# Order of transposes, value matmuls and normalisation in the window-attention part of the step plan

A Trainium2 kernel in raw Bass, reviewed for correctness before it was run.

## The reference

~~~python
import math
import jax
import jax.numpy as jnp
from jax import lax
import numpy as np
D_MODEL = 1024
BATCH = 1
SEQ = 256
DEPTH = 1
DEC_BATCH = 1
DEC_SEQ = 1024
PAST_LEN = 128
HEAD_DIM = 64
A_HEADS = 8
A_KV_HEADS = 2
A_GROUP = A_HEADS // A_KV_HEADS
B_HEADS = 8
B_KV_HEADS = 2
B_GROUP = B_HEADS // B_KV_HEADS
A_WIDTH = A_HEADS * HEAD_DIM
B_WIDTH = B_HEADS * HEAD_DIM
KV_A_WIDTH = A_KV_HEADS * HEAD_DIM
KV_B_WIDTH = B_KV_HEADS * HEAD_DIM
Q_BLOCK = 128
WINDOW = 128
GRID_W = 64
ROPE_THETA = 10000.0
AXIS_DIM = HEAD_DIM // 2
N_BUCKETS = 32
MAX_DISTANCE = 128
N_EXPERTS = 16
CAPACITY_FACTOR = 2
D_FF = 2048
N_MOD = 6
EPS = 1e-6
NEG_INF = -1e30
SPLIT_POINTS = (
    A_WIDTH,
    A_WIDTH + KV_A_WIDTH,
    A_WIDTH + 2 * KV_A_WIDTH,
    A_WIDTH + 2 * KV_A_WIDTH + B_WIDTH,
    A_WIDTH + 2 * KV_A_WIDTH + B_WIDTH + KV_B_WIDTH,
    A_WIDTH + 2 * KV_A_WIDTH + B_WIDTH + 2 * KV_B_WIDTH,
    A_WIDTH + 2 * KV_A_WIDTH + B_WIDTH + 2 * KV_B_WIDTH + D_MODEL,
)
IN_COLS = A_WIDTH + 2 * KV_A_WIDTH + B_WIDTH + 2 * KV_B_WIDTH + 2 * D_MODEL
kernel_name = "hybrid_bidir_encoder_ec_moe"
def rms_norm(x, g):
    xf = x.astype(jnp.float32)
    y = xf * lax.rsqrt(jnp.mean(xf * xf, axis=-1, keepdims=True) + EPS)
    return (y * g.astype(jnp.float32)).astype(x.dtype)
def axial_angles(n_tokens):
    rows = n_tokens // GRID_W
    row_pos = jnp.repeat(jnp.arange(rows, dtype=jnp.float32), GRID_W)
    col_pos = jnp.tile(jnp.arange(GRID_W, dtype=jnp.float32), rows)
    inv_freq = ROPE_THETA ** (-jnp.arange(0, AXIS_DIM, 2, dtype=jnp.float32) / AXIS_DIM)
    return row_pos[:, None] * inv_freq, col_pos[:, None] * inv_freq
def rotate_axis(x, ang):
    xf = x.astype(jnp.float32)
    x1, x2 = jnp.split(xf, 2, axis=-1)
    cos = jnp.cos(ang)[None, :, None, :]
    sin = jnp.sin(ang)[None, :, None, :]
    return jnp.concatenate([x1 * cos - x2 * sin, x2 * cos + x1 * sin], axis=-1).astype(x.dtype)
def axial_rope(x, ang_r, ang_c):
    return jnp.concatenate([rotate_axis(x[..., :AXIS_DIM], ang_r),
                            rotate_axis(x[..., AXIS_DIM:], ang_c)], axis=-1)
def t5_bucket(rel):
    half = N_BUCKETS // 2
    max_exact = half // 2
    base = (rel > 0).astype(jnp.int32) * half
    n = jnp.abs(rel)
    large = max_exact + (jnp.log(jnp.maximum(n, 1).astype(jnp.float32) / max_exact)
                         / math.log(MAX_DISTANCE / max_exact) * (half - max_exact)).astype(jnp.int32)
    large = jnp.minimum(large, half - 1)
    return base + jnp.where(n < max_exact, n, large)
def global_attention(q, k, v):
    b, s = q.shape[0], q.shape[1]
    nb = s // Q_BLOCK
    qb = q.reshape(b, nb, Q_BLOCK, A_KV_HEADS, A_GROUP, HEAD_DIM).transpose(1, 0, 2, 3, 4, 5)
    def one_block(qi):
        logits = jnp.einsum('bqkgd,bskd->bkgqs', qi, k, preferred_element_type=jnp.float32)
        p = jax.nn.softmax(logits, axis=-1)
        return jnp.einsum('bkgqs,bskd->bqkgd', p.astype(v.dtype), v)
    o = lax.map(one_block, qb)
    return o.transpose(1, 0, 2, 3, 4, 5).reshape(b, s, A_WIDTH)
def window_attention(q, k, v, rel_bias, sink):
    b, s = q.shape[0], q.shape[1]
    nb = s // Q_BLOCK
    nside = WINDOW // Q_BLOCK
    span = Q_BLOCK + 2 * WINDOW
    pad = ((0, 0), (WINDOW, WINDOW), (0, 0), (0, 0))
    kblk = jnp.pad(k, pad).reshape(b, nb + 2 * nside, Q_BLOCK, B_KV_HEADS, HEAD_DIM)
    vblk = jnp.pad(v, pad).reshape(b, nb + 2 * nside, Q_BLOCK, B_KV_HEADS, HEAD_DIM)
    kw = jnp.concatenate([kblk[:, j:j + nb] for j in range(2 * nside + 1)], axis=2)
    vw = jnp.concatenate([vblk[:, j:j + nb] for j in range(2 * nside + 1)], axis=2)
    qb = q.reshape(b, nb, Q_BLOCK, B_KV_HEADS, B_GROUP, HEAD_DIM)
    logits = jnp.einsum('bnqkgd,bnskd->bnkgqs', qb, kw, preferred_element_type=jnp.float32)
    qpos = jnp.arange(Q_BLOCK)
    spos = jnp.arange(span)
    rel = spos[None, :] - WINDOW - qpos[:, None]
    band = jnp.abs(rel) <= WINDOW
    kabs = jnp.arange(nb)[:, None] * Q_BLOCK - WINDOW + spos[None, :]
    inside = (kabs >= 0) & (kabs < s)
    mask = band[None, :, :] & inside[:, None, :]
    bias = rel_bias.astype(jnp.float32)[t5_bucket(rel)]
    bias = bias.transpose(2, 0, 1).reshape(B_KV_HEADS, B_GROUP, Q_BLOCK, span)
    logits = jnp.where(mask[None, :, None, None], logits + bias, NEG_INF)
    sink_l = sink.astype(jnp.float32).reshape(B_KV_HEADS, B_GROUP)[:, :, None, None]
    m = jnp.maximum(jnp.max(logits, axis=-1, keepdims=True), sink_l)
    p = jnp.exp(logits - m)
    p = p / (jnp.sum(p, axis=-1, keepdims=True) + jnp.exp(sink_l - m))
    o = jnp.einsum('bnkgqs,bnskd->bnqkgd', p.astype(v.dtype), vw)
    return o.reshape(b, s, B_WIDTH)
def expert_choice_moe(h, w_router, w_e_gate, w_e_up, w_e_down):
    b, s, d = h.shape
    n = b * s
    cap = CAPACITY_FACTOR * n // N_EXPERTS
    t = h.reshape(n, d)
    aff = jax.nn.softmax(jnp.einsum('nd,de->ne', t, w_router, preferred_element_type=jnp.float32), axis=-1)
    g, idx = lax.top_k(aff.T, cap)
    xe = t[idx]
    hid = jax.nn.silu(jnp.einsum('ecd,edf->ecf', xe, w_e_gate)) * jnp.einsum('ecd,edf->ecf', xe, w_e_up)
    ye = jnp.einsum('ecf,efd->ecd', hid, w_e_down) * g[..., None].astype(h.dtype)
    out = jnp.zeros((n, d), ye.dtype).at[idx.reshape(-1)].add(ye.reshape(-1, d))
    return out.reshape(b, s, d)
def encoder_layer(x, c, ang_r, ang_c, w_ada, b_ada, norm1_g, w_in, q_norm_g, k_norm_g, sink,
                  w_branch_a, w_branch_b, w_out, norm2_g, w_router, w_e_gate, w_e_up, w_e_down, rel_bias):
    b, s = x.shape[0], x.shape[1]
    mod = (jax.nn.silu(c) @ w_ada + b_ada)[:, None, :]
    sh1, sc1, gt1, sh2, sc2, gt2 = jnp.split(mod, N_MOD, axis=-1)
    h = rms_norm(x, norm1_g) * (1 + sc1) + sh1
    qa, ka, va, qb, kb, vb, ga, gb = jnp.split(h @ w_in, SPLIT_POINTS, axis=-1)
    qa = axial_rope(rms_norm(qa.reshape(b, s, A_HEADS, HEAD_DIM), q_norm_g), ang_r, ang_c) * (HEAD_DIM ** -0.5)
    ka = axial_rope(rms_norm(ka.reshape(b, s, A_KV_HEADS, HEAD_DIM), k_norm_g), ang_r, ang_c)
    oa = global_attention(qa, ka, va.reshape(b, s, A_KV_HEADS, HEAD_DIM)) @ w_branch_a
    ob = window_attention(qb.reshape(b, s, B_HEADS, HEAD_DIM) * (HEAD_DIM ** -0.5),
                          kb.reshape(b, s, B_KV_HEADS, HEAD_DIM),
                          vb.reshape(b, s, B_KV_HEADS, HEAD_DIM), rel_bias, sink) @ w_branch_b
    merged = jax.nn.sigmoid(ga) * oa + jax.nn.sigmoid(gb) * ob
    x = x + gt1 * (merged @ w_out)
    h2 = rms_norm(x, norm2_g) * (1 + sc2) + sh2
    x = x + gt2 * expert_choice_moe(h2, w_router, w_e_gate, w_e_up, w_e_down)
    return x
def setup_inputs(seed: int = 0) -> dict:
    key = jax.random.key(seed)
    ks = jax.random.split(key, 24)
    def nrm(k, shape, scale):
        return jax.random.normal(k, shape, jnp.float32) * scale
    def gain(k, shape):
        return 1.0 + 0.02 * jax.random.normal(k, shape, jnp.float32)
    return {
        "x_prompt": nrm(ks[0], (BATCH, SEQ, D_MODEL), 1.0),
        "x_sample": nrm(ks[1], (DEC_BATCH, DEC_SEQ, D_MODEL), 1.0),
        "c_prompt": nrm(ks[2], (BATCH, D_MODEL), 1.0),
        "c_sample": nrm(ks[3], (DEC_BATCH, D_MODEL), 1.0),
        "w_ada": nrm(ks[4], (DEPTH, D_MODEL, N_MOD * D_MODEL), 0.5 * D_MODEL ** -0.5),
        "b_ada": nrm(ks[5], (DEPTH, N_MOD * D_MODEL), 0.01),
        "norm1_g": gain(ks[6], (DEPTH, D_MODEL)),
        "w_in": nrm(ks[7], (DEPTH, D_MODEL, IN_COLS), D_MODEL ** -0.5),
        "q_norm_g": gain(ks[8], (DEPTH, HEAD_DIM)),
        "k_norm_g": gain(ks[9], (DEPTH, HEAD_DIM)),
        "sink": nrm(ks[10], (DEPTH, B_HEADS), 0.5),
        "w_branch_a": nrm(ks[11], (DEPTH, A_WIDTH, D_MODEL), A_WIDTH ** -0.5),
        "w_branch_b": nrm(ks[12], (DEPTH, B_WIDTH, D_MODEL), B_WIDTH ** -0.5),
        "w_out": nrm(ks[13], (DEPTH, D_MODEL, D_MODEL), D_MODEL ** -0.5),
        "norm2_g": gain(ks[14], (DEPTH, D_MODEL)),
        "w_router": nrm(ks[15], (DEPTH, D_MODEL, N_EXPERTS), D_MODEL ** -0.5),
        "w_e_gate": nrm(ks[16], (DEPTH, N_EXPERTS, D_MODEL, D_FF), D_MODEL ** -0.5),
        "w_e_up": nrm(ks[17], (DEPTH, N_EXPERTS, D_MODEL, D_FF), D_MODEL ** -0.5),
        "w_e_down": nrm(ks[18], (DEPTH, N_EXPERTS, D_FF, D_MODEL), D_FF ** -0.5),
        "rel_bias": nrm(ks[19], (N_BUCKETS, B_HEADS), 0.5),
        "norm_f_g": gain(ks[20], (D_MODEL,)),
    }
def reference(x_prompt, x_sample, c_prompt, c_sample, w_ada, b_ada, norm1_g, w_in, q_norm_g, k_norm_g,
              sink, w_branch_a, w_branch_b, w_out, norm2_g, w_router, w_e_gate, w_e_up, w_e_down,
              rel_bias, norm_f_g):
    def trunk(x, c):
        ang_r, ang_c = axial_angles(x.shape[1])
        for l in range(DEPTH):
            x = encoder_layer(x, c, ang_r, ang_c, w_ada[l], b_ada[l], norm1_g[l], w_in[l], q_norm_g[l],
                              k_norm_g[l], sink[l], w_branch_a[l], w_branch_b[l], w_out[l], norm2_g[l],
                              w_router[l], w_e_gate[l], w_e_up[l], w_e_down[l], rel_bias)
        return rms_norm(x, norm_f_g)
    y_prompt = trunk(x_prompt, c_prompt)
    y_sample = trunk(x_sample, c_sample)
    return (y_prompt, y_sample)
_drawn_inputs = setup_inputs
def setup_inputs(seed=0):
    import zlib
    import numpy as np
    out = dict(_drawn_inputs(seed))
    spreads = {}
    factors = {'b_ada': 8.0,
     'norm1_g': 8.0,
     'q_norm_g': 8.0,
     'k_norm_g': 8.0,
     'sink': 8.0,
     'norm2_g': 8.0,
     'rel_bias': 5.213,
     'norm_f_g': 2.952}
    for name, (base, spread) in spreads.items():
        noise = np.random.default_rng([zlib.crc32(name.encode()), seed]).standard_normal(out[name].shape)
        drawn = base * np.exp(spread * noise) if base else spread * noise
        out[name] = jnp.asarray(drawn.astype(out[name].dtype))
    for name, factor in factors.items():
        out[name] = (out[name] * factor).astype(out[name].dtype)
    return out
~~~

## The kernel before

This version passed the check below.

Parts that the change does not touch are left out, as marked.

~~~python
from contextlib import ExitStack
import numpy as np
import concourse.bass as bass
from concourse import mybir
F32 = mybir.dt.float32
BF16 = mybir.dt.bfloat16
U32 = mybir.dt.uint32
ALU = mybir.AluOpType
ACT = mybir.ActivationFunctionType
AX = mybir.AxisListType
P = 128
D = 1024
KD = D // P
SEQ, DEC = 256, 1024
TOK = SEQ + DEC
NT = TOK // P
PT_TILES = SEQ // P
HD = 64
NPAIR = 4
QKV = 1536
WIN = 128
N_BUCKETS, MAX_DISTANCE = 32, 128
GRID_W, THETA = 64, 10000.0
NE = 16
CAP_S, CAP_P = 2 * DEC // NE, 2 * SEQ // NE
SLOTS = CAP_S + CAP_P
FF = 2048
KF = FF // P
EPS = 1e-6
NEG = -1e30
RELW = 511
CH = 4096
def rope_tables():
    t = np.arange(DEC)
    inv = (THETA ** (-np.arange(0, 32, 2, dtype=np.float32) / np.float32(32))).astype(np.float32)
    row = (t // GRID_W).astype(np.float32)[:, None] * inv
    col = (t % GRID_W).astype(np.float32)[:, None] * inv
    c = np.concatenate([np.cos(row), np.cos(row), np.cos(col), np.cos(col)], 1).astype(np.float32)
    s = np.concatenate([-np.sin(row), np.sin(row), -np.sin(col), np.sin(col)], 1).astype(np.float32)
    return tuple(np.ascontiguousarray(x.reshape(8, P, HD).transpose(1, 0, 2)) for x in (c, s))
def bucket_onehot():
    rel = np.arange(RELW) - 255
    half = N_BUCKETS // 2
    exact = half // 2
    n = np.abs(rel)
    large = exact + (np.log(np.maximum(n, 1).astype(np.float32) / np.float32(exact))
                     / np.float32(np.log(MAX_DISTANCE / exact)) * np.float32(half - exact)).astype(np.int32)
    b = (rel > 0) * half + np.where(n < exact, n, np.minimum(large, half - 1))
    m = np.zeros((33, RELW), np.float32)
    m[b, np.arange(RELW)] = 1.0
    m[:, n > WIN] = 0.0
    m[32, n > WIN] = 1.0
    return m
def group_of(t):
    return 0 if t < PT_TILES else 1
def tile_at(p):
    return (p + PT_TILES) % NT
def attention_items():
    items = []
    for br in (0, 1):
        for lo, hi in ((0, PT_TILES), (PT_TILES, NT)):
            for qt in range(lo, hi):
                kts = list(range(lo, hi)) if br == 0 else list(range(max(lo, qt - 1), min(hi, qt + 2)))
                items += [(br, j, qt, kts) for j in range(NPAIR)]
    return items
def n_parts(item):
    return 2 * -(-len(item[3]) // 4)
def plan_steps(items):
    s = [("vec",)] + [("br", h) for h in range(8)]
    s += [("XP", 0), ("XP", 1), ("AR", 0), ("AR", 1), ("AC", 0), ("AR", 2), ("AC", 1), ("AR", 3), ("AC", 2),
          ("AC", 3), ("A1",), ("X", 0), ("X", 1), ("HL", 1), ("HL", 0), ("WQ", 0), ("WQ", 1), ("tab",), ("WQ", 2), ("XP", 2)]
    for t in range(NT):
        if t:
            s.append(("N", t - 1))
            if t + 1 < NT:
                s += [("X", t + 1), ("HL", t + 1)]
            if t + 2 < NT:
                s.append(("XP", t + 2))
            s.append(("Q", t - 1))
        s.append(("G", t))
    c, s_ac, t, pv, normed = 4, 4, 0, 0, set()
    first_b = next(i for i, x in enumerate(items) if x[0] == 1)
    wide = [len(x[3]) > 4 for x in items]
    def values():
        r = [("OT", pv // NPAIR)] if pv % NPAIR == NPAIR - 1 else []
        return r + [("PV", pv)]
    for i in range(first_b):
        if i == 0:
            s.append(("NA", NT - 1))
        lag = 1 if wide[i] else 2
        while t < i - lag and t < len(items):
            s += [("T", t, n) for n in range(2)] + [("TE", t, n) for n in range(2)]
            t += 1
            if pv < t - 1:
                s += values()
                pv += 1
        parts = []
        if t <= i - lag:
            parts = [("T", t, n) for n in range(n_parts(items[t]))]
            t += 1
        copies = [("TE",) + x[1:] for x in parts]
        if i >= 4 and i % NPAIR == 0:
            s.append(("RB", i // NPAIR - 1))
        early = 2 if len(parts) == 4 else 0
        s += parts[:early] + copies[:early]
        s += [("S", i), ("MX", i)]
        if i in (1, 3):
            s.append(("NB" if i == 1 else "NC", NT - 1))
        if i == 5:
            s.append(("Q", NT - 1))
        if s_ac < c and i % 2 == 0:
            s.append(("AC", s_ac))
            s_ac += 1
        s += parts[early:3]
        s += copies[early:3] if early else copies
        v = values() if pv <= (t - 2 if parts else t - 1) else []
        s.append(("EX", i))
        if v:
            s += v
            pv += 1
        s += parts[3:] + (copies[3:] if early else [])
        for g in range(pv // NPAIR):
            if g not in normed:
                s.append(("NM", g))
                normed.add(g)
        if i >= first_b - 6 and i % 2 == 0 and c < 12:
            s.append(("AR", c))
            c += 1
    def turned(i):
        r = []
        for n in range(n_parts(items[i])):
            r += [("T", i, n), ("TE", i, n)]
        return r
    for i in range(first_b, len(items) + 4, 2):
        if i == first_b:
            s.append(("Z",))
            s += [("T", t, 0), ("T", t, 1), ("TE", t, 0), ("TE", t, 1)]
        if i % NPAIR == 0 and i <= len(items):
            s.append(("RB", i // NPAIR - 1))
        if i < len(items):
            s += [("S", i), ("MX", i), ("S", i + 1), ("MX", i + 1)]
        if s_ac < c:
            s.append(("AC", s_ac))
            s_ac += 1
        if i == first_b:
            s += [("T", t, 2), ("TE", t, 2), ("T", t, 3), ("TE", t, 3)]
            t += 1
        if i < len(items):
            s += [("EX", i), ("EX", i + 1)]
        if i <= first_b + 2:
            s += values()
            pv += 1
        else:
            s += [("PV", i - 4), ("PV", i - 3)]
            pv = i - 2
        for g in range(pv // NPAIR):
            if g not in normed:
                s.append(("NM", g))
                normed.add(g)
        for k in (i - 2, i - 1):
            if first_b <= k < len(items):
                s += turned(k)
                t = k + 1
        if i % NPAIR == 0 and first_b < i <= len(items):
            s.append(("OT", i // NPAIR - 1))
        if i < len(items) and c < 12:
            s.append(("AR", c))
            c += 1
        if i == len(items):
            s.append(("WS", 0))
    assert t == len(items) and pv == len(items) and len(normed) == len(items) // NPAIR and s_ac == 12
    for m in range(KD):
        s.append(("M", m, 0))
        if m + 1 < KD:
            s.append(("WS", m + 1))
        if m == 1:
            s.append(("A2",))
        if m == KD - 1:
            s += [("WO", 0), ("WO", 1)]
        s.append(("M", m, 1))
    ns = NT - PT_TILES
    for p in range(ns):
        s.append(("O", p))
        if p == 0:
            for n in range(2):
                s += [("GD", n), ("GT", n)]
        if p >= 1:
            s.append(("X2", p - 1))
        if p >= 2:
            s.append(("RT", p - 2))
        if p >= 3:
            s.append(("AT", p - 3))
        s.append(("XO", p))
        if p == 2:
            s.append(("WS", KD + 1))
    s.append(("WS", KD + 2))
    tail = {(0, 1): [("X2", ns - 1)], (1, 0): [("RT", ns - 2), ("AT", ns - 3)], (1, 1): [("RT", ns - 1), ("AT", ns - 2), ("GD", 2)],
            (2, 0): [("AT", ns - 1), ("GD", 3)], (2, 1): [("GT", 2), ("GD", 4)], (3, 0): [("GT", 3), ("GD", 5)],
            (3, 1): [("GT", 4), ("GD", 6)], (4, 0): [("GT", 5), ("GD", 7)], (4, 1): [("GT", 6)], (5, 0): [("GT", 7)]}
    r = 0
    for m in range(KD):
        for b in range(2):
            s.append(("M2", m, b))
            s += tail.get((m, b), [])
        if m + 3 < KD:
            s.append(("WS", KD + m + 3))
        for _ in range((0, 0, 2, 3, 3, 3, 3, 2)[m]):
            s.append(("KR", r))
            r += 1
    assert r == CAP_S // 8
    s += [("FH", 0), ("FH", 1), ("FL", 0), ("O", ns), ("KM",), ("IS",), ("FH", 2), ("FH", 3), ("FL", 1), ("FL", 2), ("XO", ns),
          ("FL", 3), ("OL", 0), ("OL", 1), ("XS",), ("FH", 4), ("FH", 5), ("X2", ns), ("XH",), ("OL", 2), ("RT", ns),
          ("OL", 3), ("XO", ns + 1), ("AT", ns), ("X2", ns + 1), ("VL", 4), ("FH", 6), ("RT", ns + 1), ("AT", ns + 1), ("FH", 7)]
    s += [("SF", 0), ("FL", 5), ("K", 0), ("I",), ("SF", 1), ("SF", 2), ("XP1",), ("SF", 3)]
    return s
def t_jobs(step, items):
    k = step[0]
    if k in ("X", "X2"):
        return [(step, 0), (step, 1)]
    if k == "Q":
        return [(step, n) for n in range(3)]
    if k in ("vec", "br", "AR", "AC", "GT", "AT", "T", "OT"):
        return [(step, 0)]
    if k in ("IS", "I"):
        return [(step, n) for n in range(2 if k == "IS" else 3)]
    return []
def encoder(nc, x_p, x_s, c_p, c_s, w_ada, b_ada, n1g, w_in, qg, kg, sink, w_ba, w_bb, w_out, n2g, w_router,
            w_gate, w_up, w_down, rel_bias, nfg, rope_c, rope_s, onehot, y_p, y_s):
    items = attention_items()
    NI = len(items)
    steps = plan_steps(items)
    jobs = [j for s in steps for j in t_jobs(s, items)]
    job_at = {j: n for n, j in enumerate(jobs)}
    x_d = [x_p[0], x_s[0]]
    y_d = [y_p[0], y_s[0]]
    ada_v = w_ada[0].rearrange("(k p) n -> p k n", p=P)
    win_v = w_in[0].rearrange("(k p) n -> p k n", p=P)
    wout_v = w_out[0].rearrange("(k p) n -> p k n", p=P)
    wbr_v = [w[0].rearrange("(v j p) n -> v p j n", v=2, j=NPAIR) for w in (w_ba, w_bb)]
    acc_d = [nc.dram_tensor("acc_prompt", [SEQ, D], F32).ap(), nc.dram_tensor("acc_sample", [DEC, D], F32).ap()]
    xn_d = [nc.dram_tensor("xn_prompt", [SEQ, D], F32).ap(), nc.dram_tensor("xn_sample", [DEC, D], F32).ap()]
    brow_d = nc.dram_tensor("bias_rows", [P * 8 * RELW + 8], F32)
    def token_rows(d, t):
        g = group_of(t)
        r = (t - (PT_TILES if g else 0)) * P
        return d[g][r:r + P, :]
    with ExitStack() as ctx:
        def sb(name, shape, dt=F32):
            return ctx.enter_context(nc.sbuf_tensor(name, shape, dt))
        def sem(name):
            return ctx.enter_context(nc.semaphore(name))
        arena = sb("arena", [P, 50816])
        def at(o, *dims):
            n = int(np.prod(dims))
            v = arena[:, o:o + n]
            if len(dims) == 2:
                v = v.rearrange("p (a b) -> p a b", a=dims[0])
            if len(dims) == 3:
                v = v.rearrange("p (a b c) -> p a b c", a=dims[0], b=dims[1])
            if len(dims) == 4:
                v = v.rearrange("p (a b c d) -> p a b c d", a=dims[0], b=dims[1], c=dims[2])
            return v
        def half_words(o, *dims):
            v = arena[:, o:o + int(np.prod(dims)) // 2].bitcast(BF16)
            if len(dims) == 2:
                return v.rearrange("p (a b) -> p a b", a=dims[0])
            return v.rearrange("p (a b c) -> p a b c", a=dims[0], b=dims[1])
        hT = at(26112, 2, KD, P)
        qT = half_words(10240, NT, 2 * NPAIR, 2 * P)
        kT = half_words(20480, 2, 2, TOK)
        V = at(23552, 2, NT, P)
        R3, R4 = 28160, 40448
        RH = 29184
        ada_slot = {c: o for c, o in enumerate([0, 4096, 10240, 14336])}
        ada_slot.update({c: RH + CH * (c % 2) for c in range(4, 12)})
        wqkv = [at(ada_slot[c], KD, 512) for c in range(3)]
        wqs = [half_words(R3 + CH * c, 2, CH) for c in range(3)]
        brow = at(20480, 8, RELW)
        relb = at(26700, 8, P)[0:33]
        oneh = at(24600, RELW)[0:33]
        xt = at(R4, 2, D)
        xn = at(R4 + 2048, 2, D)
        raw = at(R4 + 4096, QKV)
        rawB = raw[:, 768:1280].rearrange("p (j v d) -> p j v d", j=NPAIR, v=2)
        sq = at(R4 + 5632, 10, HD)
        t2 = at(R4 + 6272, 10, HD)
        qf = at(R4 + 6912, 2, 10, HD)
        tabs = at(R4 + 8192, 4, 8, HD)
        modrow0 = at(R4 + 6912, 2, 512)
        Pb = at(41472, 2, 2, 1024)
        PbN = at(41472, 2, 2, 256)
        PbB = at(41472, 8, 386).rearrange("p (i h) w -> p i h w", h=2)
        PTs = [at(37376, 2, 2, 8, P), at(44560, 2, 2, 3, P)]
        on = [at(45568, 2, 512), at(39424, 2, 512)]
        rb = [at(23040, 512), at(40448, 512)]
        biasm = at(46592, 8, 386)
        modrow1 = at(49728, 2, 512)
        dg = at(46592, 2, 4, P)
        oT = half_words(10240, NT, 2 * NPAIR, 2 * P)
        hTs = [half_words(8192, 2 * KD, SEQ), half_words(0, 2 * KD, DEC)]
        mergedS = [half_words(RH, 2 * KD, SEQ), half_words(RH + 2048, 2 * KD, DEC)]
        MW = 3 * KD * P
        mw = 26112
        mws = [20480, 43520]
        mws2 = [43520, 0, 34304, 43520, 0, 34304, 43520, 31232]
        wo = [at(39424, KD, 512), at(24576, KD, 512)]
        sig = at(47616, 2, 2, 512)
        gt1b = [at(37376, D), at(7168, D)]
        wos = [half_words(20480, 2, CH), half_words(39424, 2, CH)]
        late = at(25088, 3, CAP_S)
        xo = at(12288, 2, D)
        x1 = at(14336, 2, D)
        xn2 = at(16384, 2, D)
        h2T = [at(18432, KD, P), at(19456, KD, P)]
        affS = at(24576, DEC // 2)[0:64]
        stage = [0, CH, 2 * CH]
        split = [(3 + n) * CH for n in (4, 2, 0, 1, 5, 3)]
        B = 9 * CH
        hidT = [half_words(B + 2560 * n, 2, KF, SLOTS) for n in range(2)]
        xeT = [half_words(B + 5120 + 1280 * n, 2, KD, SLOTS) for n in range(2)]
        xeS, xeP = at(B + 7680, D), at(B + 8704, D)
        xpT = at(B + 8704, KD, P)
        yeS = at(B + 9728, D)
        sil = at(B + 10752, 2, SLOTS)
        xe32 = at(B + 11072, 2, 3, CAP_S)
        hid32 = at(B + 12032, 4, SLOTS)
        xs32, xp32 = at(B + 10752, KD, CAP_S), at(B + 11776, KD, CAP_P)
        gt2S = at(B + 12672, D)
        gt2P = at(B + 13696, 256)
        fin = at(0, NT, D)
        nfb, junk = at(NT * D, D), at(24576, 4, D)
        rowS, rowP = at(B + 7680, D), at(B + 8704, 256)
        nfP, fold = at(B + 8960, 256), at(B + 9216, 4, 32)
        ident = sb("ident", [P, P])
        ones = sb("ones", [P, P])
        vec = sb("vec", [80, P])
        spare = sb("spare", [P, 5])
        vecT = sb("vecT", [P, 80])
        modT = sb("modT", [P, 48, 2])
        A1 = sb("A1", [P, KD, 2])
        A2 = sb("A2", [P, KD, 2])
        cS = sb("cS", [P, KD, 32])
        sel = sb("sel", [P, 2])
        wr = sb("wr", [P, KD, NE])
        gains = sb("gains", [P, 2, HD])
        snk = sb("snk", [P, 8])
        relc = sb("relc", [32, 8])
        nm = sb("nm", [P, 4, 2])
        den = sb("den", [P, 3, 8])
        rinv = sb("rinv", [P, 2, 8])
        rs = sb("rs", [P, 2, 8])
        qs = sb("qs", [P, 5, 10])
        yeP = sb("yeP", [P, SEQ])
        affP = yeP[0:NE]
        lg = sb("lg", [P, 2, NE])
        af = sb("af", [P, 2, NE])
        rst = sb("rst", [P, 2, 4])
        top = [sb("top_p", [NE, CAP_P]), sb("top_s", [64, CAP_S])]
        ti = [sb("ti_p", [NE, CAP_P], U32), sb("ti_s", [64, CAP_S], U32)]
        tif = [sb("tif_p", [NE, CAP_P]), sb("tif_s", [64, CAP_S])]
        top4 = vec[0:NE].rearrange("e (g c) -> e g c", g=4)
        tif4 = gains[0:NE].rearrange("e a (b c) -> e (a b) c", b=2)
        idx = [sb("idx_p", [CAP_P, NE], U32), sb("idx_s", [CAP_S, NE], U32)]
# ... lines 364 to 368 left out
        ps = ctx.enter_context(nc.psum_tensor("ps", [P, 8, 512], F32))
# ... lines 370 to 452 left out
        AHEAD = 8
        DOWN = (1, 0, 2, 3)
# ... lines 455 to 458 left out
        n_exp = lambda i, hh: 2 * i + hh + 1
        first_b = next(i for i, x in enumerate(items) if x[0] == 1)
        def window(i):
            qt, kts = items[i][2:]
            a = 1 + (kts[0] - qt + 1) * P
            z = a + len(kts) * P
            return (a, z), ((a, z + 1) if z == 385 else (a - 1, z))
        def probs(i, hh):
# ... lines 467 to 473 left out
        def piece_vec(i, n):
            return (len(items[i][3]) > 4 or items[i][0] == 1) and piece(i, n)[0] == 0
        def narrow(i):
            return items[i][0] == 0 and len(items[i][3]) <= 4
        def merge_part(s):
            if s[0] == "M":
                return 2 * s[1] + s[2], 512, mergedS[1], 512 * s[2]
            return 2 * KD + s[1], SEQ, mergedS[0], 0
        def on_of(g):
            return on[NPAIR * g >= first_b][:, g % 2]
        def rb_of(g):
            return rb[NPAIR * g >= first_b]
        block = ctx.enter_context(nc.Block())
        @block.sync
# ... lines 488 to 633 left out
        def _(gp):
# ... lines 635 to 658 left out
            for s in steps:
                k = s[0]
                if k == "RB":
                    g = s[1]
                    if g:
                        gp.wait_ge(t_done, job_at[(("OT", g - 1), 0)] + 1)
                    if NPAIR * g == first_b:
                        gp.wait_ge(pv_done, first_b)
                    gp.wait_ge(rinv_ready, g + 1)
                    gp.tensor_tensor(rb_of(g).rearrange("p (h d) -> p h d", d=HD),
# ... lines 669 to 824 left out
        def _(ac):
# ... lines 826 to 841 left out
            for s in steps:
# ... lines 843 to 922 left out
                if k == "EX":
                    i = s[1]
                    br, j, qt, kts = items[i]
                    w = len(kts) * P
                    for hh in range(2):
                        ac.wait_ge(nm_ready, 2 * i + hh + 1)
# ... lines 929 to 937 left out
                if k == "TE" and not piece_vec(*s[1:]):
# ... lines 939 to 941 left out
                    if i >= 2:
                        ac.wait_ge(pv_done, i - 1)
                    if i == first_b:
                        ac.wait_ge(o_split, first_b // NPAIR)
                    z = min(4, len(items[i][3]) - a)
                    ac.activation(PTs[items[i][0]][:, i % 2, hh, a:a + z, :], b[:, 0:z * P].rearrange("p (n q) -> p n q", n=z),
                                  ACT.Copy).then_inc(free, 1)
                if k == "WS":
                    m = s[1]
                    if m == 0:
                        ac.wait_ge(s_done, 2 * NI)
                        ac.wait_ge(t_done, job_at[(("OT", first_b // NPAIR - 1), 0)] + 1)
                    if m == KD + 1:
                        ac.wait_ge(m_done, 2 * KD)
# ... lines 956 to 1139 left out
        def _(ve):
# ... lines 1141 to 1218 left out
            for s in steps:
# ... lines 1220 to 1321 left out
                if k == "Z":
                    ve.wait_ge(bias_in, 16)
                    for c in (0, 385):
                        ve.tensor_copy(biasm[:, :, c], snk[:])
                    ve.wait_ge(e_done, 2 * first_b)
                    ve.memset(ps[:, 0:4, 0:386:385], 0.0).then_inc(z_done, 1)
                if k == "MX":
                    i = s[1]
                    br, j, qt, kts = items[i]
                    w = len(kts) * P
                    if br == 0:
                        for hh in range(2):
# ... lines 1334 to 1338 left out
                    else:
                        if i == first_b:
                            ve.wait_ge(z_done, 1)
                        old = i - 4 if i >= first_b + 4 else first_b - 2 + (i - first_b) // 2
                        ve.wait_ge(t_done, job_at[(("T", old, n_parts(items[old]) - 1), 0)] + 1)
                        ve.wait_ge(s_done, 2 * i + 2)
# ... lines 1345 to 1350 left out
                if k == "TE" and piece_vec(*s[1:]):
# ... lines 1352 to 1354 left out
                    if i >= 2:
                        ve.wait_ge(pv_done, i - 1)
                    if i == first_b:
                        ve.wait_ge(o_split, first_b // NPAIR)
                    z = min(4, len(items[i][3]) - a)
                    ve.tensor_copy(PTs[items[i][0]][:, i % 2, hh, a:a + z, :], b[:, 0:z * P].rearrange("p (n q) -> p n q", n=z))\
                        .then_inc(free, 1)
# ... lines 1362 to 1621 left out
        def _(pe):
# ... lines 1623 to 1707 left out
            for s in steps:
# ... lines 1709 to 1787 left out
                if k == "S":
                    i = s[1]
                    br, j, qt, kts = items[i]
                    k0, w = kts[0] * P, len(kts) * P
                    if i == 0:
                        drained()
# ... lines 1794 to 1807 left out
                    else:
                        pe.wait_ge(z_done, 1)
                        if i >= first_b + 2:
                            pe.wait_ge(nm_ready, 2 * i - 2)
                        scores(i, [ps[:, 2 * (i % 2) + hh, slice(*window(i)[0])] for hh in range(2)], k0, w, True)
                if k == "T":
# ... lines 1814 to 1816 left out
                    b = bank(s)
                    for q in range(min(4, len(items[i][3]) - a)):
                        ins = pe.transpose(b[:, q * P:(q + 1) * P], probs(i, hh)[:, (a + q) * P:(a + q + 1) * P], ident[:])
                    ins.then_inc(t_done, 1)
                if k == "PV":
# ... lines 1822 to 1827 left out
                    for n, kt in enumerate(kts):
                        for hh in range(2):
                            ins = pe.matmul(ps[hh * 64:hh * 64 + 64, 4, j * P:(j + 1) * P],
                                            V[:, br, kt, hh * 64:hh * 64 + 64], PTs[br][:, i % 2, hh, n, :],
                                            start=(n == 0), stop=(n == len(kts) - 1), tile_position=(0, 64 * hh))
                    ins.then_inc(pv_done, 1)
                if k == "OT":
# ... lines 1835 to 1906 left out
                if k == "O":
# ... lines 1908 to 1920 left out
                    for part in (order[:-1], order[-1:]):
                        if p == NT - PT_TILES and len(part) == 1:
                            pe.wait_ge(merged_ready, 3 * KD)
                        for h in range(2):
# ... lines 1925 to 2076 left out
_INS = ["x_prompt", "x_sample", "c_prompt", "c_sample", "w_ada", "b_ada", "norm1_g", "w_in", "q_norm_g", "k_norm_g",
        "sink", "w_branch_a", "w_branch_b", "w_out", "norm2_g", "w_router", "w_e_gate", "w_e_up", "w_e_down",
        "rel_bias", "norm_f_g"]
def kernel(**inputs):
# ... lines 2081 to 2085 left out
    for name, a in [(n, inputs[n]) for n in _INS] + [("rope_c", cos), ("rope_s", sin), ("onehot", bucket_onehot())]:
        a = np.ascontiguousarray(a)
        arrays[name] = a
        args.append(nc.dram_tensor(name, a.shape, mybir.dt.from_np(a.dtype), kind="ExternalInput").ap())
    for name, shape in (("y_prompt", (1, SEQ, D)), ("y_sample", (1, DEC, D))):
        args.append(nc.dram_tensor(name, shape, F32, kind="ExternalOutput").ap())
# ... lines 2092 to 2095 left out
~~~

## The change

The second loop over the attention items in `plan_steps` schedules the window-attention items two at a time. The change splits the block of probability transposes. The transposes of item `i - 2` now come before the value matmuls of items `i - 4` and `i - 3`, those of item `i - 1` come after them, and the normalisation step follows. TensorE then alternates between transposes and value matmuls, so the PSUM copies of one item can overlap the matmuls of another. GpSimd, ScalarE, VectorE and TensorE walk the same step list and `job_at` is computed from it, so job numbers and bank rotation follow the new order.

~~~diff
--- before.py
+++ after.py
@@ -149,19 +149,20 @@
             s += [("EX", i), ("EX", i + 1)]
         if i <= first_b + 2:
             s += values()
             pv += 1
-        else:
+        if first_b <= i - 2 < len(items):
+            s += turned(i - 2)
+        if i > first_b + 2:
             s += [("PV", i - 4), ("PV", i - 3)]
             pv = i - 2
+        if first_b <= i - 2 < len(items):
+            s += turned(i - 1)
+            t = i
         for g in range(pv // NPAIR):
             if g not in normed:
                 s.append(("NM", g))
                 normed.add(g)
-        for k in (i - 2, i - 1):
-            if first_b <= k < len(items):
-                s += turned(k)
-                t = k + 1
         if i % NPAIR == 0 and first_b < i <= len(items):
             s.append(("OT", i // NPAIR - 1))
         if i < len(items) and c < 12:
             s.append(("AR", c))
~~~

## The check

The check is the build for the chip, then a run in the instruction-level simulator with its race detector on. The run must end, and the outputs must be finite and agree with the reference within bounds. The ways it can end:

A. it passes
B. a data race: two accesses to the same memory (SBUF, PSUM or DRAM) that nothing orders, a PSUM bank conflict among them
C. a semaphore race: a wait that different increments can meet, or an increment or clear that is not ordered with a wait and can change what the wait sees
D. deadlock or hang: instructions wait on each other for ever, whether the build finds the cycle, the simulator stops, or the run times out
E. NaN or inf turns up in an output or on the way
F. wrong values: finite, but they differ from the reference by more than the check allows
G. a read of memory that was never written or still holds another tile's data, or an access out of bounds
H. the build refuses the kernel: no space, an operand or instruction that the hardware rules do not allow, or a check of the builder such as low-precision accumulation
I. the chip stops the program with an error

## The review, before the run

**Numbers.** Branch A has 2·4 + 8·4 = 40 items, so `first_b` = 40, and there are 80 items in all. The changed loop runs i = 40, 42, …, 82. Each branch B item has two or three key tiles, so `n_parts` is 2. Piece 0 is copied by VectorE (`piece_vec`) and piece 1 by ScalarE.

**Steady state, i ≥ 44.**
- `TE(i-2)` writes the `PTs[1]` slot that `PV(i-4)` reads. `wait_ge(pv_done, i - 1)`, taken for item i-2, asks for i-3 completions, which is `PV(i-4)`. That matmul now comes after the copy in the list, but it runs on another engine.
- TensorE reaches `PV(i-4)` after only `T(i-2,0)` and `T(i-2,1)`. Their banks are freed by earlier jobs, so two transpose banks suffice.
- `TE(i-1)` needs `PV(i-3)`, which is now issued before `T(i-1)`. Safe.
- `PV(i-4)` reads copies made one iteration earlier. Safe.
- When a group starts, bank 4 must have been drained by the previous `NM`. That step sits at the end of the previous iteration. Safe.

**Probability slots.** `PbB` holds four items. `MX(i)` waits for the last transpose of item i-4 through `t_done` and `job_at`. `T(i-4)` and `T(i-3)` are both in iteration i-2. Safe.

**Score banks.** `S` waits `nm_ready >= 2*i - 2`, which is `MX(i-2)`. Unchanged.

**Plan asserts.** `t = i` gives 80 at i = 80. `pv = i - 2` gives 80 at i = 82. All groups receive `NM`. The asserts hold.

**The handover, i = 42.** This place deserves the least trust. `i <= first_b + 2` holds, so `values()` emits `OT(9)` and `PV(39)`, and `pv` becomes 40. Only now can `NM(9)` be scheduled: after i = 40, `pv` is 39, so only groups 0 to 8 are normalised.

- The old list was `OT(9), PV(39), NM(9), turned(40), turned(41)`.
- The new list is `OT(9), PV(39), turned(40), turned(41), NM(9)`.

The copies of item 40 carry a wait that no other item has:

`if i == first_b: ve.wait_ge(o_split, first_b // NPAIR)`

ScalarE has the same line. Both ask for `o_split >= 10`, the split of every branch A group including group 9. The wait covers shared memory. `PTs[1]` covers words 44560–46095 and `on[0]` covers 45568–46591. Group 9 uses slot 1 of `on[0]`, from 46080, so 16 columns overlap.

Group 9's output sits in PSUM bank 4 after `PV(39)` and must be read out by `NM(9)` before it can be split. The `NM` handler is not shown. The Trainium skill's PSUM page says GpSimd and DMA cannot access PSUM and TensorE only writes it, so the reader is VectorE or ScalarE.

Both of those engines meet item 40's copy first. VectorE stops at `TE(40,0)` and ScalarE at `TE(40,1)`, with `o_split` at 9. `NM(9)` lies behind them in whichever stream holds it, and even a split done on GpSimd needs its result. The tenth increment cannot happen. TensorE then runs out of transpose banks, or stops at `PV(40)` waiting for the copies.

In the steady state a copy waits for work on TensorE, which can proceed. Here it waits for work queued behind itself on its own engine. The diff changes only the plan, so the wait is still there.

**Other failures.** Shapes, dtypes, arithmetic and allocation are unchanged. The waits that guard the shared storage remain, so a hang comes before any overwrite. The remaining doubt is the hidden `NM` and `o_split` code: if the drain of bank 4 were attached to another step, the order might survive.

Chances: A 5%, B 2%, C 1%, D 90%, E 0.5%, F 0.5%, G 0.5%, H 0.5%, I 0%.

Forecast: D.

## The result

The version deadlocked.

~~~text
DeadlockException: Deadlock detected!
simulate(): machine quiescent with 13 timeline(s) still parked — deadlock:
  core 0 I-120: parked on SemWait { wait: SyncWait { sync_type: semaphore, id: 122, ant_name: Some("t_done"), wait_mode: sem_ge_imm, wait_value: Some(234), wait_reg: None }, receive_overhead_ns: 0 }
  core 0 I-12380: parked on DeviceAcquire { device: Engine { engine: PE, component: WAIT_STAGE }, role: OTHER, parts: DeviceParts { mask: 65535, mode: 0 } }
  core 0 I-12380: parked on SemWait { wait: SyncWait { sync_type: semaphore, id: 124, ant_name: Some("t_free1"), wait_mode: sem_ge_imm, wait_value: Some(65), wait_reg: None }, receive_overhead_ns: 29 }
  core 0 I-12381: parked on DeviceAcquire { device: Engine { engine: PE, component: WAIT_STAGE }, role: OTHER, parts: DeviceParts { mask: 65535, mode: 0 } }
  core 0 I-12383: parked on DeviceAcquire { device: Engine { engine: PE, component: WAIT_STAGE }, role: OTHER, parts: DeviceParts { mask: 65535, mode: 0 } }
  core 0 I-2712: parked on SemWait { wait: SyncWait { sync_type: semaphore, id: 150, ant_name: Some("o_split"), wait_mode: sem_ge_imm, wait_value: Some(10), wait_reg: None }, receive_overhead_ns: 8 }
  core 0 I-2714: parked on DeviceAcquire { device: Engine { engine: Activation, component: WAIT_STAGE }, role: OTHER, parts: DeviceParts { mask: 65535, mode: 0 } }
  core 0 I-528: parked on SemWait { wait: SyncWait { sync_type: semaphore, id: 149, ant_name: Some("o_norm"), wait_mode: sem_ge_imm, wait_value: Some(10), wait_reg: None }, receive_overhead_ns: 35 }
  core 0 I-530: parked on DeviceAcquire { device: Engine { engine: Pool, component: WAIT_STAGE }, role: OTHER, parts: DeviceParts { mask: 65535, mode: 0 } }
  core 0 I-533: parked on DeviceAcquire { device: Engine { engine: Pool, component: WAIT_STAGE }, role: OTHER, parts: DeviceParts { mask: 65535, mode: 0 } }
  core 0 I-6215: parked on SemWait { wait: SyncWait { sync_type: semaphore, id: 150, ant_name: Some("o_split"), wait_mode: sem_ge_imm, wait_value: Some(10), wait_reg: None }, receive_overhead_ns: 7 }
  core 0 I-6217: parked on DeviceAcquire { device: Engine { engine: DVE, component: WAIT_STAGE }, role: OTHER, parts: DeviceParts { mask: 65535, mode: 0 } }
  Core 0: PL waits for DVE, DVE waits for PL.
  The program has branches, so an instruction said to be still to come may never run.
  Core 0: PL is stuck at I-528 (TensorTensor, kernel.py:678): o_norm (Sem149) is 9 and must be >= 10. DVE I-6221 (TensorTensor, kernel.py:1373) would add 1, but comes 4 instructions after I-6215, where DVE is stuck; 10 more instructions would add to it.
[cut]
~~~

## Why

**The lines.** The change moves the step `NM` behind the transposes of items 40 and 41 in one iteration of the second loop over the attention items in `plan_steps`. The copies of item 40 carry a wait that needs that `NM`. VectorE and ScalarE both have it:

`if i == first_b: ve.wait_ge(o_split, first_b // NPAIR)` and the same line with `ac`.

With `first_b` = 40 both ask for `o_split >= 10`.

**The order at i = 42.** After i = 40, `pv` is 39, so only groups 0 to 8 have an `NM`. At i = 42 `values()` emits `OT(9)` and `PV(39)`, and `pv` becomes 40.

- Before: `OT(9), PV(39), NM(9), turned(40), turned(41)`.
- After: `OT(9), PV(39), turned(40), turned(41), NM(9)`.

**The cycle, each side placed first.**

- On VectorE, I-6215 waits for `o_split` 10. I-6221, which would add 1 to `o_norm`, comes 4 instructions later in the same stream.
- On GpSimd, I-528 is a `TensorTensor` that waits for `o_norm >= 10` and sees 9.
- The tool states both halves: "PL waits for DVE, DVE waits for PL". So the missing `o_split` increment lies on GpSimd, at I-528 or behind it.

By the plan, I-6215 is the copy of item 40's first piece and I-6221 belongs to `NM(9)`. The handlers that raise `o_norm` and `o_split` are left out, so this match rests on the values 9 and 10 and on the step order.

**The other parked engines are consequences.**

- ScalarE stands at I-2712 on the same `o_split >= 10`. By the plan this is the copy of item 40's second piece.
- TensorE waits on `t_free1`, by its name the release of a transpose bank. The bank handler is left out, but a release by the stopped copies or by a step behind them fits.
- I-120 waits for `t_done >= 234`. Counting jobs: `vec` and `br` 9, `AR`/`AC` 0–3 8, `X` 20, `Q` 30, transposes of items 0–39 144, `OT` 0–9 10, `AR`/`AC` 4–7 8. That is 229. Items 40 and 41 take jobs 230 to 233, and `AR(8)` is job 234. That job follows `NM(9)` in the list, so the count agrees with a stop in this iteration.

**Repair.** None is shown. The smallest one the evidence supports is to emit the pending `NM` inside the handover branch, after its `pv += 1`:

`if i <= first_b + 2:` … `pv += 1`, then a copy of the loop `for g in range(pv // NPAIR)`.

This puts `NM(9)` ahead of `turned(40)`, as in the version that passed, and keeps the new order for i ≥ 44 (not run). Moving the existing loop up instead of copying it would not do: at i = 82 the last group becomes complete only after that point, and the plan's assert on `len(normed)` would fail.

Removing the `o_split` wait would break this cycle, but the wait covers storage that is shared. `PTs[1]` covers words 44560–46095, and `on[0]` starts at 45568, so 528 words are shared: all of group 8's slot, where the copies of item 41 already land, and 16 words of group 9's slot, which item 53 is the first to reach, as the first odd item with three key tiles.

The split of `turned` around `PV(i - 4)` for i ≥ 44 has no part in this cycle, which closes at i = 42.

**Not settled.** The run stops before the new order of the later iterations is tried, so whether it works with the hidden bank rotation is unknown. At which transpose TensorE stands, and which engine owns I-120, are not settled either.

## On a chip

Yes: the cycle lies in the engines' own instruction streams and semaphore waits, so nothing on a chip would break it, and the run would hang until the timeout. This rests on the code, the tool's message, and the Trainium skill's page on debugging hangs, which names an unsatisfiable set of semaphore waits as a cause; no chip run is shown.

## The review in hindsight

The forecast and the cause were right. The deciding step was to treat i = 42 apart from the steady state and write out the old and new lists: "The new list is `OT(9), PV(39), turned(40), turned(41), NM(9)`". Setting that beside the wait guarded by `if i == first_b` gave the cycle.

The review allowed for a split on GpSimd, and the message shows GpSimd in that place. It also offered two stopping points for TensorE; the run shows a wait on `t_free1`, which fits the first.

One part stays untested. "so two transpose banks suffice" was stated for i ≥ 44 without the bank handler in view, and the run never got that far.

## What to carry to other kernels

When a shared step list is reordered, check the trips at both ends of the loop separately, every early trip that takes another branch included (here the second, i = 42): a wait guarded by a test such as `i == first_b` exists on one trip only, and the steady state says nothing about it. For each wait, find the step that leads to the needed increment and place it in the stream of the waiting engine. If that step stands later in the same stream, even by way of another engine, the program stops. A wait that guards overlapping storage should be satisfied earlier rather than removed.
